# A change to a kernel

A Trainium2 kernel in raw Bass. Each change is traced through the code before it is run; then its result is given, and at the end why.

## The inputs

From the reference program:

~~~python
D_MODEL = 2048
BATCH = 1
SEQ = 512
DEPTH = 1
GRID_W = 64
HEAD_DIM = 128
MIX_WIDTH = D_MODEL
NA_WIDTH = MIX_WIDTH // 2
DA_WIDTH = MIX_WIDTH - NA_WIDTH
NA_HEADS = NA_WIDTH // HEAD_DIM
DA_HEADS = DA_WIDTH // HEAD_DIM
DA_QK_DIM = HEAD_DIM // 2
NA_WIN_ROWS_MAX = 8
NA_WIN_COLS = 16
T5_BUCKETS = 32
T5_MAX_DIST = 128
D_FF = -(-8 * D_MODEL // (3 * 256)) * 256
Q_BLOCK = 128
EPS = 1e-6
PROJ_WIDTH = 3 * NA_WIDTH + 2 * DA_HEADS * 2 * DA_QK_DIM + DA_WIDTH
kernel_name = "hybrid_na_diffattn_adaln_block"
_drawn_inputs = setup_inputs
def setup_inputs(seed: int = 0) -> dict:
    key = jax.random.key(seed)
    ks = jax.random.split(key, 20)
    f32 = jnp.float32
    D = D_MODEL
    nrm = lambda k, shape, s: jax.random.normal(k, shape, f32) * s
    return {
        "x": nrm(ks[0], (BATCH, SEQ, D), 1.0),
        "c": nrm(ks[1], (BATCH, D), 1.0),
        "w_ada": nrm(ks[2], (DEPTH, D, 6 * D), 0.5 * D ** -0.5),
        "b_ada": nrm(ks[3], (DEPTH, 6 * D), 0.01),
        "norm1_g": 1.0 + nrm(ks[4], (DEPTH, D), 0.02),
        "w_in": nrm(ks[5], (DEPTH, D, PROJ_WIDTH), D ** -0.5),
        "na_rpb": nrm(ks[6], (DEPTH, NA_HEADS, 2 * NA_WIN_ROWS_MAX - 1, 2 * NA_WIN_COLS - 1), 0.5),
        "na_out_g": 1.0 + nrm(ks[7], (DEPTH, NA_WIDTH), 0.02),
        "da_lambda": nrm(ks[8], (DEPTH, 4, DA_QK_DIM), 0.1),
        "da_subln_g": 1.0 + nrm(ks[9], (DEPTH, HEAD_DIM), 0.02),
        "t5_table": nrm(ks[10], (T5_BUCKETS, DA_HEADS), 0.5),
        "w_out": nrm(ks[11], (DEPTH, MIX_WIDTH, D), MIX_WIDTH ** -0.5),
        "norm2_g": 1.0 + nrm(ks[12], (DEPTH, D), 0.02),
        "w_gate": nrm(ks[13], (DEPTH, D, D_FF), D ** -0.5),
        "w_up": nrm(ks[14], (DEPTH, D, D_FF), D ** -0.5),
        "w_down": nrm(ks[15], (DEPTH, D_FF, D), D_FF ** -0.5),
        "final_g": 1.0 + nrm(ks[16], (D,), 0.02),
    }
def setup_inputs(seed=0):
    import zlib
    import numpy as np
    out = dict(_drawn_inputs(seed))
    spreads = {}
    factors = {'b_ada': 3.978,
     'norm1_g': 8.0,
     'na_out_g': 8.0,
     'da_lambda': 5.745,
     'da_subln_g': 8.0,
     't5_table': 2.825,
     'norm2_g': 8.0,
     'final_g': 2.906}
    for name, (base, spread) in spreads.items():
        noise = np.random.default_rng([zlib.crc32(name.encode()), seed]).standard_normal(out[name].shape)
        drawn = base * np.exp(spread * noise) if base else spread * noise
        out[name] = __import__('jax').numpy.asarray(drawn.astype(out[name].dtype))
    for name, factor in factors.items():
        out[name] = (out[name] * factor).astype(out[name].dtype)
    return out
~~~

## The kernel

This version passes the check below. Parts that the changes do not touch are left out, as marked.

~~~python
import math
from contextlib import ExitStack
import numpy as np
import concourse.bass as bass
from concourse import mybir
from concourse.alu_op_type import AluOpType as ALU
F32 = mybir.dt.float32
F32R = mybir.dt.float32r
ACT = mybir.ActivationFunctionType
AX = mybir.AxisListType
P = 128
D = 2048
S = 512
KT = D // P
QB = S // P
NH = 16
NAH = 8
GW = 64
# ... lines 19 to 24 left out
HALF = KT // 2
PW = HALF * P
DK = (6, 5)
# ... lines 28 to 39 stand in the diff
def bucket_starts():
# ... lines 41 to 44 left out
def layer(nc, x, c, w_ada, b_ada, norm1_g, w_first, w_in, rpb, na_g, lam_p, sub_g, t5, w_out, norm2_g, w_gu, w_down,
          final_g, out):
    ctx = ExitStack()
    with ctx:
        def sb(name, cols, dt=F32, parts=P):
            return ctx.enter_context(nc.sbuf_tensor(name, [parts, cols], dt))
# ... lines 51 to 56 left out
        X = sb("X", KT * S)
# ... lines 58 to 63 left out
        sq = sb("sq", 2 * S)
# ... lines 65 to 67 left out
        ones = sb("ones", P)
        ident = sb("ident", P)
        modp = sb("modp", 6 * KT * 2)
        mod = sb("mod", 6 * KT)
        st = sb("st", 8)
        bT = sb("bT", 6 * KT)
# ... lines 74 to 80 stand in the diff
        nmax = sb("nmax", 8)
        overlay = (nc.sbuf_base + 31) // 32 * 32
        att = sb("att", 8192)
        adar = sb("adar", 2 * 1024)
# ... lines 85 to 88 left out
        gate, ftile = gf[:, 0:S], gf[:, S:2 * S]
# ... lines 90 to 95 left out
        V = att[:, 13 * S:14 * S]
# ... lines 97 to 102 stand in the diff
        Pb = [bank("P0"), bank("P1")]
        Sb = [bank("S0"), bank("S1")]
        Tb = [bank("T0"), bank("T1")]
        Ob = bank("O")
        Mb = bank("M")
        raw_in = [sem(f"raw_in{i}") for i in range(RAW_A)]
        hi_done, lo_done = sem("hi_done"), sem("lo_done")
        used = sem("used")
        ada_in = [sem("ada_in0"), sem("ada_in1")]
        first_in = [sem(f"first_in{i}") for i in range(8)]
        first_dot, ada_dot, kept = sem("first_dot"), sem("ada_dot"), sem("kept")
        c_in, x_in, par_in, xb_in = sem("c_in"), [sem(f"x_in{i}") for i in range(4)], sem("par_in"), \
# ... lines 115 to 118 left out
        sq_made, sq_summed = sem("sq_made"), sem("sq_summed")
        mod1_step, n_ready, h_f = sem("mod1_step"), sem("n_ready"), sem("h_f")
        mod_ready, h_hi, h_ready = sem("mod_ready"), sem("h_hi"), sem("h_ready")
        lam_dot, lam_exp, lam_ready = sem("lam_dot"), sem("lam_exp"), sem("lam_ready")
        root_made, rstd_made = sem("root_made"), sem("rstd_made")
# ... lines 124 to 128 left out
        v_turned, v_ready = sem("v_turned"), sem("v_ready")
        pv_done, o_out = sem("pv_done"), sem("o_out")
        o_sq, o_sum, o_root, o_inv = sem("o_sq"), sem("o_sum"), sem("o_root"), sem("o_inv")
# ... lines 132 to 134 left out
        na_scaled = sem("na_scaled")
# ... lines 136 to 141 left out
        y_made, y_out = sem("y_made"), sem("y_out")
        def blocks(ap):
            return ap.rearrange("p (q t) -> p q t", t=P)
        def w_parts(slot):
            if slot < 2:
                return W_hi[:, slot * PW:slot * PW + PW], W_lo[:, slot * PW:slot * PW + PW]
            return W2_hi[:, :], W2_lo[:, :]
# ... lines 149 to 158 stand in the diff
            if not isinstance(value, int):
# ... lines 160 to 165 stand in the diff
        @block.sync
        def _(sp):
            def load(slot, src, cols):
                sp.dma_start(raw[:, slot * PW:slot * PW + cols], src).then_inc(raw_in[slot], 16)
            def load_head(p, w):
                load(w, w_in[bass.ds(6 * p + (w - 6 * FIRST), 1)].rearrange("a p n -> (a p) n"), PW)
            def load_ada(half, u):
                sp.dma_start(adar[:, half * 1024:half * 1024 + 1024],
                             w_ada[bass.ds(64 + u, 1)].rearrange("a p n -> (a p) n")).then_inc(ada_in[half], 16)
# ... lines 175 to 203 left out
            for w in (0, 1):
                sp.wait_ge(lo_done, KT - 1 + w)
                load(w, w_in[w], PW)
            sp.wait_ge(biased, 4)
            load(5, w_in[5], PW)
# ... lines 209 to 240 stand in the diff
                    for j in range(4):
                        sp.wait_ge(lo_done, n0 + 4 * f + (j - 3))
                        load(j, w_gu[bass.ds(cc * (4 * FC) + 4 * f + j, 1)].rearrange("a p n -> (a p) n"), PW)
                with sp.Fori(0, KT // 2) as m:
                    for j in range(4):
                        sp.wait_ge(lo_done, n0 + 4 * m + (4 * FC + j - 3))
                        src = w_down[bass.ds(cc * KT + 2 * m + j // 2, 1)].rearrange("a p n -> (a p) n")
                        k0 = DK[0] * P * (j % 2)
                        load(j, src[:, k0:k0 + DK[j % 2] * P], DK[j % 2] * P)
# ... lines 250 to 259 stand in the diff
                wh, wl = w[0][:, j * P:j * P + P], w[1][:, j * P:j * P + P]
# ... lines 261 to 264 left out
            def piece(n, slot, bank, src_hi, src_lo, kts, last_k, between=()):
                pe.wait_ge(lo_done, n + 1)
                for j, k in enumerate(kts):
                    if j in between:
                        between[j]()
# ... lines 270 to 276 stand in the diff
                            between[i]()
                        if b not in seen:
                            pe.wait_ge(lo_done, n1 + b + 1)
# ... lines 280 to 287 left out
            def scores(a, kind, q):
# ... lines 289 to 294 left out
                for m in range(maps):
# ... lines 296 to 299 left out
                    pe.matmul(Sb[t % 2][:, :], qs[r, q * P:q * P + P], ks[r, :], start=True, stop=True)\
# ... lines 301 to 308 stand in the diff
                tr.then_inc(v_turned, 1)
# ... lines 310 to 328 left out
            def all_sum(n_added):
                pe.wait_ge(sq_added, n_added)
                pe.matmul(Mb[:, :], ones[:, :], sqacc[:, :], start=True, stop=True).then_inc(stat_made, 1)
            def head_piece(p, w, between=()):
                piece(6 * p + (PH + w), w % 2, Pb[(w // 2) % 2], H_hi, H_lo, half_kts(w % 2), KT - 1, between)
            def step(p, a, kind, na_sum=False):
                def at(f, *args):
                    return {HALF // 2: lambda: f(a, *args)}
                scores(a, kind, 0)
                pe.wait_ge(v_out, p)
# ... lines 339 to 351 stand in the diff
                pe.wait_ge(q_out, p + 1)
# ... lines 353 to 358 stand in the diff
                    head_piece(p, 5, at(head_sum) if kind == "da" else ())
# ... lines 360 to 372 left out
                head_piece(2, 5, {0: lambda: turn_probs(1, 2), 2: lambda: turn_probs(1, 3), 5: lambda: weigh(1)})
# ... lines 374 to 380 stand in the diff
            def first_tile(k, h):
                pe.wait_ge(lo_done, k + 1)
# ... lines 383 to 397 left out
            double_step()
# ... lines 399 to 405 stand in the diff
            def mix_tile(k):
                pe.wait_ge(mix_ready_p, k + 1) if k < HALF else pe.wait_ge(mix_ready, k - HALF + 1)
            pe.wait_ge(v_out, NH)
            pe.wait_ge(k_out, NH)
# ... lines 410 to 421 left out
            def gate_up(n0, f):
                for g in range(2):
                    yield g
                    for h in range(2):
                        piece(n0 + 4 * f + (2 * g + h), h, Pb[g], H_hi, H_lo, half_kts(h), KT - 1)
# ... lines 427 to 444 left out
            with pe.Fori(1, CH) as cc:
                chunk(cc, False)
# ... lines 447 to 456 stand in the diff
                if w == 6:
                    p, w = p + 1, 0
                split(6 * p + (PH + w), w % 2, w, landings(w, p))
# ... lines 460 to 470 left out
            def take_turned(a, k):
                act.wait_ge(turned, 4 * a + (k + 1))
                act.activation(PT[k], Tb[k % 2][:, :], ACT.Copy).then_inc(turned_out, 1)
            def o_square(a):
                act.wait_ge(pv_done, a + 1)
                act.activation(sq[:, 0:S], Ob[:, :], ACT.Square).then_inc(o_sq, 1)
            def o_rooted(a):
# ... lines 478 to 483 stand in the diff
            def step(p, pkind, a, kind, na_sum=False):
                split_head(p, 1)
                exp(a, kind, 0)
                exp(a, kind, 1)
                split_head(p, 2)
                exp(a, kind, 2)
# ... lines 490 to 499 stand in the diff
                take_turned(a, 2)
# ... lines 501 to 506 stand in the diff
                        mix_high(k)
                if kind == "da":
# ... lines 509 to 514 stand in the diff
            def mix_high(k):
                act.activation(H_hi[:, k * S:k * S + S], X[:, k * S:k * S + S], ACT.Copy).then_inc(mix_hi, 1)
            def double_step():
                take_first(0, 0, Sb[0], backwards(qT), q_out, -q_scale("na"))
                take_first(0, 1, Sb[1], kT, k_out, 1.0)
                split_head(2, 1)
                take_first(0, 2, Tb[0], vT, v_out, 1.0)
# ... lines 522 to 527 stand in the diff
                exp(0, "na", 2)
# ... lines 529 to 550 left out
            for dst, src in ((bT, b_ada), (gn1, norm1_g), (gsub, sub_g), (gn2, norm2_g), (gfin, final_g), (gna, na_g)):
                act.dma_start(dst[:, :], src).then_inc(par_in, 16)
# ... lines 553 to 570 stand in the diff
            first_tile(1, 1, 16)
            with act.Fori(1, KT // 2) as i:
# ... lines 573 to 579 left out
            step(NAH, "da", NAH - 1, "na")
            with act.Fori(NAH + 1, NH - 1) as p:
# ... lines 582 to 630 stand in the diff
                n = CP * cc + MLP0 + 4 * f
                pair = isinstance(f, int) and f == 0
                if not pair:
# ... lines 634 to 642 stand in the diff
                for j in range(1, 4):
                    split_down(cc, i, j)
                if nxt:
# ... lines 646 to 652 stand in the diff
                with act.Fori(0, KT // 2 - 1) as i:
# ... lines 654 to 661 left out
        def _(dve):
            def split(n, slot, raw_slot, cols=PW):
                dve.wait_ge(hi_done, n + 1)
                hi, lo = w_parts(slot)
                dve.tensor_tensor(lo[:, 0:cols], raw[:, raw_slot * PW:raw_slot * PW + cols], hi[:, 0:cols].bitcast(F32),
                                  ALU.subtract).then_inc(lo_done, 1)
            def split_head(p, w):
                split(6 * p + (PH + w), w % 2, w % 6)
            def dot(wt, acc, count_sem):
# ... lines 671 to 680 stand in the diff
                if q == 0:
# ... lines 682 to 697 left out
            def normalise(a, kind, q):
# ... lines 699 to 719 left out
            def take_v(a):
                dve.wait_ge(v_turned, a + 1)
                dve.tensor_copy(V, Mb[:, :]).then_inc(v_ready, 1)
            def take_o(a, kind):
                dst = blocks(X[:, bass.ds(a * S, S)])
                if kind == "na":
                    dve.wait_ge(pv_done, a + 1)
                    dve.tensor_copy(dst, backwards(Ob[:, :])).then_inc(o_out, 1)
                    return
                dve.wait_ge(o_root, a - (NAH - 1))
                dve.reciprocal(rstd[:, :], root[:, :]).then_inc(o_inv, 1)
                dve.wait_ge(o_inv, a - (NAH - 1))
                dve.scalar_tensor_tensor(dst, backwards(Ob[:, :]), gsub[:, 0:1], backwards(rstd[:, :]), ALU.mult, ALU.mult)\
                    .then_inc(o_out, 1)
            def all_rstd(n):
# ... lines 735 to 788 stand in the diff
                    bias_scores(0, "na", q)
# ... lines 790 to 807 left out
            def na_scale(ks):
                for k in ks:
                    xk = X[:, k * S:k * S + S]
                    dve.scalar_tensor_tensor(xk, xk, gna[:, k:k + 1], rstd[:, :], ALU.mult, ALU.mult)\
                        .then_inc(na_scaled, 1)
            def add_mod(lo, hi, done):
                halves = modp[:, 2 * lo:2 * hi].rearrange("p (n h) -> p n h", h=2)
                dve.tensor_tensor(mod[:, lo:hi], halves[:, :, 0], halves[:, :, 1], ALU.add).then_inc(mod_ready, 1)
                dve.wait_ge(mod_ready, done + 1)
                dve.tensor_tensor(mod[:, lo:hi], mod[:, lo:hi], bT[:, lo:hi], ALU.add).then_inc(mod_ready, 1)
                dve.wait_ge(mod_ready, done + 2)
# ... lines 819 to 833 stand in the diff
                    dve.wait_ge(kept, k - 1)
                for j in range(4):
                    dve.wait_ge(first_in[4 * h + j], count)
                    dot(first[4 * h + j], 4 * h + j, first_dot)
                dve.wait_ge(first_dot, 4 * k + 4)
                dve.tensor_copy(modp[:, bass.ds(4 * k, 4)], st[:, 4 * h:4 * h + 4]).then_inc(kept, 1)
            def first_low(k, h):
                split(k, h, h, 6 * P)
                dve.wait_ge(h_hi, k + 1)
# ... lines 843 to 848 stand in the diff
                first_dots(2 * i, 0, 16 * i + 16)
                first_low(2 * i - 1, 1)
                first_dots(2 * i + 1, 1, 16 * i + 16)
# ... lines 852 to 891 stand in the diff
                dve.wait_ge(used, n_used)
                xm = X[:, bass.ds(m * S, S)]
                dve.scalar_tensor_tensor(xm, bank[:, :], mod[:, bass.ds(m + g0, 1)], xm, ALU.mult, ALU.add)\
# ... lines 895 to 930 stand in the diff
                    dve.wait_ge(mlp_ready, k - 3)
                dve.scalar_tensor_tensor(E0[k % 4], X[:, k * S:k * S + S], s2[:, k:k + 1], rstd[:, :],
                                         ALU.mult, ALU.mult).then_inc(t_made, 1)
# ... lines 934 to 940 left out
            for k in range(KT):
                if k + 2 < KT:
# ... lines 943 to 951 stand in the diff
                if not (isinstance(f, int) and f == 0):
                    for j in range(1, 4):
                        split(n + j, j % 2, j)
                split(n + 4, 0, 0, DK[0] * P if last_one else PW)
                dve.wait_ge(gated, t + 1)
                dve.wait_ge(used, n + 4)
                dve.wait_ge(mlp_ready, t + KT)
                dve.tensor_tensor(ftile, gate, Pb[1][:, :], ALU.mult).then_inc(f_made, 1)
                dve.wait_ge(f_hi, t + 1)
                dve.tensor_tensor(F_lo[:, bass.ds(f * S, S)], ftile, F_hi[:, bass.ds(f * S, S)].bitcast(F32),
                                  ALU.subtract).then_inc(mlp_ready, 1)
# ... lines 963 to 989 left out
        def _(pool):
# ... lines 991 to 1019 left out
            pool.affine_select(out=ident[:, :], in_=ident[:, :], compare_op=ALU.not_equal, fill=1.0, base=0,
# ... lines 1021 to 1033 stand in the diff
                    if n:
                        wait_before(pool, pool_passed, bias_step, 3 * a + n)
                    if n < 2:
                        part, base, sign = grid[GW * r:GW * r + GW, :, 0:GW - WIN], WIN // 2 - GW + 1, 1
                    else:
                        part, base, sign = grid[GW * r:GW * r + GW, :, WIN:GW], GW - 1 - WIN // 2 - 1, -1
                    pool.affine_select(out=part, in_=part, compare_op=ALU.is_ge, fill=fill, base=base,
# ... lines 1041 to 1046 stand in the diff
            def add_square(k, n):
                xk = X[:, bass.ds(k * S, S)]
                pool.tensor_tensor(sq[:, S:2 * S], xk, xk, ALU.mult).then_inc(pool_sq, 1)
                pool.wait_ge(pool_sq, n + 1)
                pool.tensor_tensor(sqacc[:, :], sqacc[:, :], sq[:, S:2 * S], ALU.add).then_inc(sq_added, 1)
# ... lines 1052 to 1054 left out
            def first_mod(k):
# ... lines 1056 to 1058 left out
                pair, both = modp[:, bass.ds(4 * k, 4)].rearrange("p (t h) -> p t h", h=2), mod1[:, :, bass.ds(k, 1)]
# ... lines 1060 to 1063 left out
                pool.tensor_scalar(s1[:, bass.ds(k, 1)], mod[:, bass.ds(k + KT, 1)], 1.0, gn1[:, bass.ds(k, 1)],
                                   ALU.add, ALU.mult).then_inc(mod1_step, 1)
                pool.wait_ge(mod1_step, 3 * k + 3)
                pool.wait_ge(n_ready, k + 1)
                pool.tensor_scalar(xk, xk, s1[:, bass.ds(k, 1)], mod[:, bass.ds(k, 1)], ALU.mult, ALU.add)\
                    .then_inc(h_f, 1)
# ... lines 1070 to 1081 stand in the diff
            for a in range(FIRST):
                pool.wait_ge(o_out, a + 1)
# ... lines 1084 to 1155 left out
~~~

## The check

Each version is built for the chip and then run in the instruction-level simulator with its race detector on. The run must end, and the outputs must be finite and agree with the reference within bounds. A version can fail by a data race, a semaphore race, a deadlock, NaN or inf, wrong values, a read of memory that it has not written, or a refusal by the build. The simulator fills memory that was never written with NaN and refuses most reads of bytes that still belong to an earlier tile. The race detector takes semaphore waits and drains, with what follows from them, as order. Queue order serves between TensorE's matmuls and transposes, except in the row-tile case below; on another engine it does not order a compute instruction's write after an earlier compute instruction's read, whatever the distance. It also counts as data races, when nothing orders them, two engines on one PSUM bank and 32-partition quadrant, reads included; two matmuls from different row tiles of one tiling mode into one bank and quadrant; and two Pool instructions in which different Q7 cores both read or both write the same 16 partitions, the cores being counted from each operand's start partition. A wait on an engine's compute instruction covers its earlier compute instructions. Most reads of SBUF or PSUM bytes last written under another tensor's name are refused, padding included.

## Change 1, to the kernel above

~~~diff
--- before.py
+++ after.py
@@ -28,12 +28,15 @@
 EPS = 1e-6
 LAM_INIT = 0.8 - 0.6 * math.exp(-0.3 * 0)
 BIG = 1e30
+LAG = 4
 BW = 2 * (NAH - 1) * GW
 RAW_A, RAW_B = 6, 4
 FIRST = 2
 PH = KT - 6 * FIRST
 WO0 = 6 * NH + PH
-AH = 8
+AN, AD, AO = 8, 4, 8
+ADA_D = AN * (NAH - FIRST)
+ADA_O = ADA_D + AD * (NH - NAH - 2)
 MLP0 = WO0 + 2 * KT
 CP = 4 * FC + 2 * KT
 PAD = 64
@@ -74,7 +77,7 @@
         gn1, gn2, gfin = sb("gn1", KT), sb("gn2", KT), sb("gfin", KT)
         gna, gsub = sb("gna", NAH), sb("gsub", 1)
         s1, s2 = sb("s1", KT), sb("s2", KT)
-        eps = sb("eps", 1)
+        eps, root_warm = sb("eps", 1), sb("root_warm", 1)
         lams = sb("lams", 4 * 64)
         ldot, lexp, nlam = sb("ldot", 2), sb("lexp", 2), sb("nlam", 1)
         rs, rr = sb("rs", 8), sb("rr", 8)
@@ -97,6 +100,7 @@
         bias = att[:, 14 * S:14 * S + BW]
         first = [att[:, 1024 * s:1024 * s + 1024] for s in range(8)]
         bias_of = [raw[:, 5 * PW:5 * PW + BW], gf[:, 0:BW]]
+        sq1 = [sq[:, 0:S], sq[:, S:2 * S], gate, ftile]
         qkv1 = [X[:, S * (KT - 3 + i):S * (KT - 2 + i)] for i in range(3)]
         rpb_d = nc.dram_tensor("rpb_d", [2 * PAD + NAH * RR * RC], F32, kind="Internal")
         t5_d = nc.dram_tensor("t5_d", [NAH, 1024], F32, kind="Internal")
@@ -149,10 +153,10 @@
         def landings(slot, group):
             return 16 * group + 16 * (1 - FIRST) + (16 * HALF if slot < 2 else 0)
         PAIR1 = [(b, k) for k in range(HALF) for b in range(2)]
-        PAIR2 = [(0, k) for k in range(HALF, HALF + 3)]
-        for k in range(HALF + 3, KT - 1):
-            PAIR2 += [(0, k), (1, k - 3)]
-        PAIR2 += [(1, k) for k in range(KT - 4, KT - 1)] + [(0, KT - 1), (1, KT - 1)]
+        PAIR2 = [(0, k) for k in range(HALF, HALF + LAG)]
+        for k in range(HALF + LAG, KT - 1):
+            PAIR2 += [(0, k), (1, k - LAG)]
+        PAIR2 += [(1, k) for k in range(KT - 1 - LAG, KT - 1)] + [(0, KT - 1), (1, KT - 1)]
         PAIR_SRC = (0, 2, 1, 3)
         def wait_before(eng, passed, what, value):
             eng.wait_ge(what, value)
@@ -160,6 +164,8 @@
                 eng.sem_inc(passed, 1)
         def backwards(ap):
             return blocks(ap)[:, :, ::-1]
+        def ada_of(p, kind):
+            return (AN * p - AN * (FIRST + 1), AN) if kind == "na" else (AD * p + (ADA_D - AD * (NAH + 1)), AD)
         def score_no(a, kind):
             return 4 * a if kind == "na" else 8 * a - 4 * NAH
         block = ctx.enter_context(nc.Block())
@@ -209,32 +215,39 @@
             for w in range(6):
                 sp.wait_ge(lo_done, 6 * FIRST + PH + w + 1)
                 load_head(FIRST + 1, w)
-            def head_loads(p):
-                u = AH * (p - (FIRST + 1))
-                for v in range(AH):
+            def head_loads(p, kind):
+                u, each = ada_of(p, kind)
+                for v in range(max(each, 6)):
                     if v < 6:
                         sp.wait_ge(lo_done, 6 * p + (PH + v + 1))
                         load_head(p + 1, v)
+                    if v >= each:
+                        continue
                     if v >= 2 or not isinstance(p, int):
                         sp.wait_ge(ada_dot, u + (v - 1))
                     load_ada(v % 2, u + v)
-            head_loads(FIRST + 1)
-            with sp.Fori(FIRST + 2, NH - 1) as p:
-                head_loads(p)
+            head_loads(FIRST + 1, "na")
+            with sp.Fori(FIRST + 2, NAH + 1) as p:
+                head_loads(p, "na")
+            with sp.Fori(NAH + 1, NH - 1) as p:
+                head_loads(p, "da")
             for w in range(RAW_B):
                 sp.wait_ge(lo_done, 6 * (NH - 1) + PH + w + 1)
                 load(w, w_out[PAIR_SRC[w]], PW)
-            with sp.Fori(0, 7) as i:
-                for j in range(4):
-                    sp.wait_ge(lo_done, 4 * i + (WO0 + j + 1))
-                    load(j, w_out[bass.ds(4 * i + (4 + j), 1)].rearrange("a p n -> (a p) n"), PW)
-                    sp.wait_ge(ada_dot, 4 * i + (6 * NH + j - 1))
-                    load_ada(j % 2, 4 * i + (6 * NH + j))
             for j in range(4):
-                sp.wait_ge(lo_done, MLP0 - 4 + j + 1)
-                load(j, w_gu[PAIR_SRC[j]], PW)
-                sp.wait_ge(ada_dot, 6 * NH + 28 + j - 1)
-                load_ada(j % 2, 6 * NH + 28 + j)
+                sp.wait_ge(lo_done, WO0 + j + 1)
+                load(j, w_out[4 + j], PW)
+            def out_loads(i, load_next):
+                for v in range(AO):
+                    if v < 4:
+                        sp.wait_ge(lo_done, 4 * i + (WO0 + v + 1))
+                        load_next(v)
+                    u = AO * i + (ADA_O - AO + v)
+                    sp.wait_ge(ada_dot, u - 1)
+                    load_ada(v % 2, u)
+            with sp.Fori(1, KT // 2 - 1) as i:
+                out_loads(i, lambda j: load(j, w_out[bass.ds(4 * i + (4 + j), 1)].rearrange("a p n -> (a p) n"), PW))
+            out_loads(KT // 2 - 1, lambda j: load(j, w_gu[PAIR_SRC[j]], PW))
             def mlp_loads(cc, f0):
                 n0 = CP * cc + MLP0
                 with sp.Fori(f0, FC) as f:
@@ -250,10 +263,10 @@
             mlp_loads(0, 1)
             with sp.Fori(1, CH) as cc:
                 mlp_loads(cc, 0)
-            for g in range(4):
-                sp.wait_ge(y_made, 4 * g + 4)
-                sp.dma_start(out[:, 4 * g * S:4 * (g + 1) * S], X[:, 4 * g * S:4 * (g + 1) * S]).then_inc(y_out, 16)
-            sp.wait_ge(y_out, 64)
+            for g in range(KT // 2):
+                sp.wait_ge(y_made, 2 * g + 2)
+                sp.dma_start(out[:, 2 * g * S:2 * (g + 1) * S], X[:, 2 * g * S:2 * (g + 1) * S]).then_inc(y_out, 16)
+            sp.wait_ge(y_out, 16 * KT // 2)
         @block.tensor
         def _(pe):
             def tile(bank, w, j, src_hi, src_lo, k, start, stop):
@@ -270,7 +283,7 @@
                     mm = tile(bank, w_parts(slot), j, src_hi, src_lo, k, k == 0, k == last_k)
                 mm.then_inc(used, 1)
             def pair(n, banks, ready, between1=(), between2=()):
-                for order, slots, n1, between in ((PAIR1, (0, 1), n, between1), (PAIR2, (2, 1), n + 2, between2)):
+                for order, slots, n1, between in ((PAIR1, (0, 2), n, between1), (PAIR2, (1, 2), n + 2, between2)):
                     seen = set()
                     for i, (b, k) in enumerate(order):
                         if i in between:
@@ -301,8 +314,8 @@
                         .then_inc(scored, 1)
             def turn_v(a, kind):
                 pe.wait_ge(v_out, a + 1)
-                if kind == "da":
-                    pe.wait_ge(o_out, a)
+                if kind == "da" and not (isinstance(a, int) and a == NAH):
+                    pe.wait_ge(o_root, a - NAH)
                 vs = qkv1[2] if isinstance(a, int) and a == 1 else vT
                 for k in range(QB):
                     tr = pe.transpose(Mb[:, k * P:k * P + P], vs[:, k * P:k * P + P], ident[:, :])
@@ -339,13 +352,13 @@
                 head_piece(p, 0, at(scores, kind, 1))
                 scores(a, kind, 2)
                 head_piece(p, 1, at(scores, kind, 3))
-                if na_sum:
-                    pe.wait_ge(o_root, a - NAH)
-                    all_sum(NAH)
-                    pe.wait_ge(root_made, 2)
                 turn_v(a, kind)
                 pe.wait_ge(k_out, p)
                 head_piece(p, 2)
+                if na_sum:
+                    pe.wait_ge(o_out, a)
+                    pe.wait_ge(v_ready, a + 1)
+                    all_sum(NAH)
                 turn_probs(a, 0)
                 head_piece(p, 3, at(turn_probs, 1))
                 turn_probs(a, 2)
@@ -353,6 +366,7 @@
                 head_piece(p, 4, at(turn_probs, 3))
                 weigh(a)
                 if na_sum:
+                    pe.wait_ge(root_made, 2)
                     head_piece(p, 5, {2: lambda: scores(p, kind, 0), 4: lambda: head_sum(a),
                                       7: lambda: scores(p, kind, 1)})
                 else:
@@ -374,7 +388,7 @@
             pe.wait_ge(const_ready, 2)
             for k in range(KT):
                 pe.wait_ge(sq_made, k + 1)
-                pe.matmul(Mb[:, :], ones[:, :], sq[:, (k % 2) * S:(k % 2) * S + S], start=(k == 0),
+                pe.matmul(Mb[:, :], ones[:, :], sq1[k % 4], start=(k == 0),
                           stop=(k == KT - 1)).then_inc(sq_summed, 1)
             pe.wait_ge(id_ready, 2)
             first_banks = (Sb[0], Sb[1], Tb[0], Tb[1], Ob, Pb[1])
@@ -399,7 +413,8 @@
             with pe.Fori(FIRST + 1, NAH) as p:
                 step(p, p - 1, "na")
             step(NAH, NAH - 1, "na")
-            with pe.Fori(NAH + 1, NH - 1) as p:
+            step(NAH + 1, NAH, "da")
+            with pe.Fori(NAH + 2, NH - 1) as p:
                 step(p, p - 1, "da")
             step(NH - 1, NH - 2, "da", na_sum=True)
             last = NH - 1
@@ -447,10 +462,10 @@
             all_sum(NAH + 2 * KT)
         @block.scalar
         def _(act):
-            def split(n, slot, raw_slot, count, cols=PW, slot_wait=True):
+            def split(n, slot, raw_slot, count, cols=PW, slot_free=2):
                 act.wait_ge(raw_in[raw_slot], count)
-                if slot_wait:
-                    act.wait_ge(used, n - 1)
+                if slot_free:
+                    act.wait_ge(used, n + (1 - slot_free))
                 act.activation(w_parts(slot)[0][:, 0:cols], raw[:, raw_slot * PW:raw_slot * PW + cols],
                                ACT.Copy).then_inc(hi_done, 1)
             def split_head(p, w):
@@ -478,6 +493,7 @@
                 act.wait_ge(o_sum, a - (NAH - 1))
                 act.activation(root[:, :], Mb[:, :], ACT.Sqrt, bias=eps[:, 0:1], scale=1.0 / P).then_inc(o_root, 1)
             def all_root(n, width):
+                act.activation(root_warm[:, :], eps[:, :], ACT.Sqrt)
                 act.wait_ge(stat_made, n - 1) if n > 1 else act.wait_ge(sq_summed, KT)
                 act.activation(root[:, :], Mb[:, :], ACT.Sqrt, bias=eps[:, 0:1], scale=1.0 / width)\
                     .then_inc(root_made, 1)
@@ -490,10 +506,10 @@
                 exp(a, kind, 3)
                 split_head(p, 3)
                 take_out(p, 1, Pb[0], backwards(qT), q_out, -q_scale(pkind))
+                split_head(p, 4)
+                take_turned(a, 0)
                 if na_sum:
                     all_root(2, NAH * P)
-                split_head(p, 4)
-                take_turned(a, 0)
                 take_turned(a, 1)
                 split_head(p, 5)
                 take_out(p, 3, Pb[1], kT, k_out, 1.0)
@@ -501,6 +517,7 @@
                 take_turned(a, 3)
                 split_head(p, 6)
                 if na_sum:
+                    act.wait_ge(lo_done, WO0)
                     act.wait_ge(na_scaled, NAH)
                     act.wait_ge(used, WO0 - 1)
                     for k in range(4):
@@ -509,6 +526,7 @@
                     o_square(a)
                     o_rooted(a)
                 if na_sum:
+                    split(WO0 + 1, 2, 1, landings(1, NH), slot_free=0)
                     for k in range(4, HALF):
                         mix_high(k)
                 take_out(p, 5, Pb[0], vT, v_out, 1.0)
@@ -522,6 +540,8 @@
                 take_first(1, 0, Tb[1], backwards(qkv1[0]), q_out, -q_scale("na"))
                 take_first(1, 1, Ob, qkv1[1], k_out, 1.0)
                 take_first(1, 2, Pb[1], qkv1[2], v_out, 1.0)
+                act.wait_ge(lam_dot, 2)
+                act.activation(lexp[:, :], ldot[:, :], ACT.Exp).then_inc(lam_exp, 1)
                 exp(0, "na", 0)
                 exp(0, "na", 1)
                 split_head(2, 2)
@@ -553,18 +573,16 @@
             act.dma_start(lams[:, :], lam_p.partition_broadcast(P)).then_inc(par_in, 16)
             act.wait_ge(c_in, 16)
             act.activation(csb[:, :], csb[:, :], ACT.Silu).then_inc(cs_ready, 1)
-            act.wait_ge(lam_dot, 2)
-            act.activation(lexp[:, :], ldot[:, :], ACT.Exp).then_inc(lam_exp, 1)
             for k in range(KT):
                 act.wait_ge(x_in[k // 4], 16)
-                if k >= 2:
-                    act.wait_ge(sq_summed, k - 1)
-                act.activation(sq[:, (k % 2) * S:(k % 2) * S + S], X[:, k * S:k * S + S], ACT.Square)\
+                if k >= 4:
+                    act.wait_ge(sq_summed, k - 3)
+                act.activation(sq1[k % 4], X[:, k * S:k * S + S], ACT.Square)\
                     .then_inc(sq_made, 1)
             act.wait_ge(const_ready, 3)
             all_root(1, D)
             def first_tile(k, h, count):
-                split(k, h, h, count, 6 * P, slot_wait=not isinstance(k, int))
+                split(k, h, h, count, 6 * P, slot_free=0 if isinstance(k, int) else 2)
                 act.wait_ge(h_f, k + 1)
                 act.activation(H_hi[:, bass.ds(k * S, S)], X[:, bass.ds(k * S, S)], ACT.Copy).then_inc(h_hi, 1)
             first_tile(0, 0, 16)
@@ -582,49 +600,49 @@
                 step(p, "da", p - 1, "da")
             step(NH - 1, "da", NH - 2, "da", na_sum=True)
             last = NH - 1
-            def split_out(i, j, slot=None):
+            def split_out(i, j, slot=None, slot_free=2):
                 if j == 4:
                     i, j = i + 1, 0
-                split(4 * i + (WO0 + j), j % 2 if slot is None else slot, j, landings(j, i + NH), slot_wait=slot is None)
+                split(4 * i + (WO0 + j), j % 2 if slot is None else slot, j, landings(j, i + NH),
+                      slot_free=slot_free)
             exp(last, "da", 0)
-            split_out(0, 1)
             mix_high(8)
             mix_high(9)
             exp(last, "da", 1)
+            split_out(0, 2, 1, 3)
             mix_high(10)
             mix_high(11)
             exp(last, "da", 2)
-            act.wait_ge(lo_done, WO0)
-            split_out(0, 2, 2)
             mix_high(12)
             mix_high(13)
             exp(last, "da", 3)
             act.wait_ge(o_out, NH - 1)
             mix_high(14)
-            split_out(0, 3)
             for k in range(QB):
                 take_turned(last, k)
+                if k == 0:
+                    split_out(0, 3, 2, 2)
             o_square(last)
             o_rooted(last)
+            split_out(0, 4, slot_free=4)
             act.wait_ge(o_out, NH)
             mix_high(KT - 1)
-            split_out(0, 4)
             with act.Fori(1, KT // 2) as i:
                 for j in range(1, 5):
                     split_out(i, j)
-            split_out(KT // 2, 1)
-            split_out(KT // 2, 2, 2)
+            split_out(KT // 2, 1, 2, 0)
+            split_out(KT // 2, 2, 1, 3)
             all_root(3, D)
             for k in range(KT):
                 act.wait_ge(t_made, k + 1)
                 act.activation(H_hi[:, k * S:k * S + S], E0[k % 4], ACT.Identity, bias=mod[:, 3 * KT + k:3 * KT + k + 1])\
                     .then_inc(h2_hi, 1)
                 if k == HALF + 1:
-                    split_out(KT // 2, 3)
+                    split_out(KT // 2, 3, 2)
             def mlp_group(cc, q):
                 return (CP // 4) * cc + q + (NH + KT // 2)
-            def split_gu(cc, f, j):
-                split(CP * cc + MLP0 + 4 * f + j, j % 2, j, landings(j, mlp_group(cc, f)))
+            def split_gu(cc, f, j, slot_free=2):
+                split(CP * cc + MLP0 + 4 * f + j, j % 2, j, landings(j, mlp_group(cc, f)), slot_free=slot_free)
             def split_down(cc, i, j):
                 split(CP * cc + MLP0 + 4 * i + (4 * FC + j), j % 2, j, landings(j, mlp_group(cc, i + FC)), DK[j % 2] * P)
             def gate_up(cc, f, nxt):
@@ -634,9 +652,12 @@
                     split_gu(cc, f, 1)
                     split_gu(cc, f, 2)
                     split_gu(cc, f, 3)
+                else:
+                    nxt()
                 act.wait_ge(used, n + (3 if pair else 2))
                 act.activation(gate, Pb[0][:, :], ACT.Silu).then_inc(gated, 1)
-                nxt()
+                if not pair:
+                    nxt()
                 act.wait_ge(f_made, cc * FC + f + 1)
                 act.activation(F_hi[:, bass.ds(f * S, S)], ftile, ACT.Copy).then_inc(f_hi, 1)
             def down(cc, i, nxt):
@@ -646,7 +667,7 @@
                     nxt()
             def chunk(cc, last_one, f0=0):
                 if f0:
-                    gate_up(cc, 0, lambda: split_gu(cc, 1, 0))
+                    gate_up(cc, 0, lambda: split_gu(cc, 1, 0, 4))
                 with act.Fori(f0, FC - 1) as f:
                     gate_up(cc, f, lambda: split_gu(cc, f + 1, 0))
                 gate_up(cc, FC - 1, lambda: split_down(cc, 0, 0))
@@ -671,10 +692,11 @@
                 half = acc % 2
                 dve.tensor_tensor_reduce(wt, wt, csb[:, half * 1024:half * 1024 + 1024], 1.0, 0.0, ALU.mult, ALU.add,
                                          st[:, acc:acc + 1]).then_inc(count_sem, 1)
-            def ada(p, v):
+            def ada(p, kind, v):
+                u, _ = ada_of(p, kind)
                 if v == 0:
                     dve.wait_ge(kept, p + (KT - FIRST - 1))
-                dve.wait_ge(ada_in[v % 2], 8 * AH * p + (16 * (v // 2 + 1) - 8 * AH * (FIRST + 1)))
+                dve.wait_ge(ada_in[v % 2], 8 * u + 16 * (v // 2 + 1))
                 dot(adar[:, (v % 2) * 1024:(v % 2) * 1024 + 1024], v, ada_dot)
             def bias_scores(a, kind, q):
                 maps = 1 if kind == "na" else 2
@@ -735,54 +757,83 @@
                 dve.wait_ge(root_made, n)
                 dve.reciprocal(rstd[:, :], root[:, :]).then_inc(rstd_made, 1)
                 dve.wait_ge(rstd_made, n)
-            def keep(p):
-                dve.wait_ge(ada_dot, AH * p + (AH - AH * (FIRST + 1)))
-                dve.tensor_copy(modp[:, bass.ds(AH * p + (64 - AH * (FIRST + 1)), AH)], st[:, 0:AH]).then_inc(kept, 1)
-            def step(p, a, kind, na_sum=False):
+            def keep(p, kind):
+                u, each = ada_of(p, kind)
+                dve.wait_ge(ada_dot, u + each)
+                dve.tensor_copy(modp[:, bass.ds(u + 64, each)], st[:, 0:each]).then_inc(kept, 1)
+            def na_step(p, a):
                 split_head(p, 1)
-                bias_scores(a, kind, 0)
-                bias_scores(a, kind, 1)
+                bias_scores(a, "na", 0)
+                bias_scores(a, "na", 1)
                 split_head(p, 2)
-                if kind == "da":
-                    normalise(a, kind, 0)
-                bias_scores(a, kind, 2)
-                if kind == "da":
-                    normalise(a, kind, 1)
-                bias_scores(a, kind, 3)
+                bias_scores(a, "na", 2)
+                bias_scores(a, "na", 3)
                 split_head(p, 3)
-                if kind == "na":
-                    normalise(a, kind, 0)
-                    normalise(a, kind, 1)
-                normalise(a, kind, 2)
-                normalise(a, kind, 3)
-                if na_sum:
-                    dve.wait_ge(o_out, a)
-                    all_rstd(2)
+                for q in range(QB):
+                    normalise(a, "na", q)
                 take_v(a)
-                if na_sum:
-                    split_head(p, 4)
-                    na_scale(range(0, 4))
-                    split_head(p, 5)
-                    na_scale(range(4, NAH))
-                    dve.wait_ge(na_scaled, NAH)
-                    split_head(p, 6)
-                    bias_scores(p, kind, 0)
-                    take_o(a, kind)
-                    bias_scores(p, kind, 1)
-                    return
-                ada(p, 0)
+                ada(p, "na", 0)
                 split_head(p, 4)
-                ada(p, 1)
-                ada(p, 2)
-                ada(p, 3)
+                ada(p, "na", 1)
+                ada(p, "na", 2)
+                ada(p, "na", 3)
                 split_head(p, 5)
-                ada(p, 4)
-                ada(p, 5)
+                ada(p, "na", 4)
+                ada(p, "na", 5)
                 split_head(p, 6)
-                take_o(a, kind)
-                ada(p, 6)
-                ada(p, 7)
-                keep(p)
+                take_o(a, "na")
+                ada(p, "na", 6)
+                ada(p, "na", 7)
+                keep(p, "na")
+            def da_step(p, a, o_left=True):
+                split_head(p, 1)
+                bias_scores(a, "da", 0)
+                bias_scores(a, "da", 1)
+                split_head(p, 2)
+                normalise(a, "da", 0)
+                bias_scores(a, "da", 2)
+                normalise(a, "da", 1)
+                bias_scores(a, "da", 3)
+                split_head(p, 3)
+                normalise(a, "da", 2)
+                normalise(a, "da", 3)
+                take_v(a)
+                split_head(p, 4)
+                if o_left:
+                    take_o(a - 1, "da")
+                ada(p, "da", 0)
+                split_head(p, 5)
+                ada(p, "da", 1)
+                ada(p, "da", 2)
+                split_head(p, 6)
+                ada(p, "da", 3)
+                keep(p, "da")
+            def last_step():
+                p, a = NH - 1, NH - 2
+                split_head(p, 1)
+                bias_scores(a, "da", 0)
+                bias_scores(a, "da", 1)
+                take_o(a - 1, "da")
+                split_head(p, 2)
+                normalise(a, "da", 0)
+                bias_scores(a, "da", 2)
+                normalise(a, "da", 1)
+                bias_scores(a, "da", 3)
+                split_head(p, 3)
+                normalise(a, "da", 2)
+                normalise(a, "da", 3)
+                take_v(a)
+                split_head(p, 4)
+                dve.wait_ge(o_out, a)
+                all_rstd(2)
+                split_head(p, 5)
+                na_scale(range(0, NAH))
+                dve.wait_ge(na_scaled, NAH)
+                split_head(p, 6)
+                bias_scores(p, "da", 0)
+                split(WO0 + 1, 2, 1)
+                take_o(a, "da")
+                bias_scores(p, "da", 1)
             def double_step():
                 split_head(2, 1)
                 for q in range(QB):
@@ -819,15 +870,6 @@
             dve.memset(ones[:, :], 1.0).then_inc(const_ready, 1)
             dve.memset(nmax[:, :], 0.0).then_inc(const_ready, 1)
             dve.memset(eps[:, :], EPS).then_inc(const_ready, 1)
-            dve.wait_ge(par_in, 16 * 7)
-            for m in range(2):
-                dve.tensor_tensor_reduce(lams[:, 128 * m:128 * m + 64], lams[:, 128 * m:128 * m + 64], lams[:, 128 * m + 64:128 * m + 128],
-                                         1.0, 0.0, ALU.mult, ALU.add, ldot[:, m:m + 1]).then_inc(lam_dot, 1)
-            dve.tensor_scalar(gsub[:, :], gsub[:, :], 1.0 - LAM_INIT, None, ALU.mult).then_inc(lam_dot, 1)
-            dve.wait_ge(lam_exp, 1)
-            dve.scalar_tensor_tensor(nlam[:, :], lexp[:, 1:2], LAM_INIT, lexp[:, 0:1], ALU.subtract, ALU.subtract)\
-                .then_inc(lam_ready, 1)
-            all_rstd(1)
             dve.wait_ge(cs_ready, 1)
             def first_dots(k, h, count):
                 if not isinstance(k, int):
@@ -843,6 +885,7 @@
                 dve.tensor_tensor(H_lo[:, bass.ds(k * S, S)], X[:, bass.ds(k * S, S)],
                                   H_hi[:, bass.ds(k * S, S)].bitcast(F32), ALU.subtract).then_inc(h_ready, 1)
             first_dots(0, 0, 16)
+            all_rstd(1)
             first_dots(1, 1, 16)
             first_low(0, 0)
             with dve.Fori(1, KT // 2) as i:
@@ -852,40 +895,45 @@
                 first_low(2 * i, 0)
             first_low(KT - 1, 1)
             split_head(2, 0)
+            dve.wait_ge(par_in, 16 * 7)
+            for m in range(2):
+                dve.tensor_tensor_reduce(lams[:, 128 * m:128 * m + 64], lams[:, 128 * m:128 * m + 64], lams[:, 128 * m + 64:128 * m + 128],
+                                         1.0, 0.0, ALU.mult, ALU.add, ldot[:, m:m + 1]).then_inc(lam_dot, 1)
+            dve.tensor_scalar(gsub[:, :], gsub[:, :], 1.0 - LAM_INIT, None, ALU.mult).then_inc(lam_dot, 1)
             double_step()
-            with dve.Fori(FIRST + 1, NAH) as p:
-                step(p, p - 1, "na")
-            step(NAH, NAH - 1, "na")
-            with dve.Fori(NAH + 1, NH - 1) as p:
-                step(p, p - 1, "da")
-            step(NH - 1, NH - 2, "da", na_sum=True)
+            dve.wait_ge(lam_exp, 1)
+            dve.scalar_tensor_tensor(nlam[:, :], lexp[:, 1:2], LAM_INIT, lexp[:, 0:1], ALU.subtract, ALU.subtract)\
+                .then_inc(lam_ready, 1)
+            with dve.Fori(FIRST + 1, NAH + 1) as p:
+                na_step(p, p - 1)
+            da_step(NAH + 1, NAH, False)
+            with dve.Fori(NAH + 2, NH - 1) as p:
+                da_step(p, p - 1)
+            last_step()
             last = NH - 1
             heads_kept = KT + NH - 2 - FIRST
             def mix_low(k):
                 dve.wait_ge(mix_hi, k + 1)
                 dve.tensor_tensor(H_lo[:, k * S:k * S + S], X[:, k * S:k * S + S],
                                   H_hi[:, k * S:k * S + S].bitcast(F32), ALU.subtract).then_inc(mix_ready, 1)
-            split(WO0 + 1, 1, 1)
             normalise(last, "da", 0)
             mix_low(8)
             bias_scores(last, "da", 2)
+            split(WO0 + 2, 1, 2)
             normalise(last, "da", 1)
             mix_low(9)
-            split(WO0 + 2, 2, 2)
             bias_scores(last, "da", 3)
             normalise(last, "da", 2)
             mix_low(10)
-            mix_low(11)
             normalise(last, "da", 3)
             take_v(last)
+            mix_low(11)
             mix_low(12)
             mix_low(13)
+            split(WO0 + 3, 2, 3)
             mix_low(14)
-            split(WO0 + 3, 1, 3)
             dve.wait_ge(kept, heads_kept)
-            add_mod(2 * KT, 5 * KT, 0)
-            dve.scalar_tensor_tensor(s2[:, :], mod[:, 4 * KT:5 * KT], 1.0, gn2[:, :], ALU.add, ALU.mult)\
-                .then_inc(mod_ready, 1)
+            add_mod(2 * KT, 3 * KT, 0)
             take_o(last, "da")
             mix_low(KT - 1)
             def update_x(m, bank, g0, n_used):
@@ -895,36 +943,41 @@
                     .then_inc(x_new, 1)
             for g in range(4):
                 dve.wait_ge(xb_in[g], 16)
-            def out_pair(i, is_first=False):
-                banks = (Pb[1], Pb[0]) if is_first else Tb
-                def ada_out(j):
-                    dve.wait_ge(ada_in[j % 2], 32 * i + (48 * NH + 16 * (j // 2 + 1)))
-                    dot(adar[:, (j % 2) * 1024:(j % 2) * 1024 + 1024], j, ada_dot)
+            split(WO0 + 4, 0, 0)
+            update_x(0, Pb[1], 2 * KT, WO0 + 3)
+            update_x(1, Pb[0], 2 * KT, WO0 + 4)
+            def out_pair(i):
+                def ada_out(v):
+                    dve.wait_ge(ada_in[v % 2], 8 * AO * i + (8 * (ADA_O - AO) + 16 * (v // 2 + 1)))
+                    dot(adar[:, (v % 2) * 1024:(v % 2) * 1024 + 1024], v, ada_dot)
                 n = 4 * i + WO0
-                dve.wait_ge(kept, i + heads_kept)
-                if is_first:
-                    ada_out(0)
-                    ada_out(1)
-                    update_x(2 * i, banks[0], 2 * KT, n + 3)
-                    split(n + 4, 0, 0)
-                else:
-                    split(n + 1, 1, 1)
-                    ada_out(0)
-                    split(n + 2, 0, 2)
-                    update_x(2 * i, banks[0], 2 * KT, n + 2)
-                    ada_out(1)
-                    split(n + 3, 1, 3)
-                    split(n + 4, 0, 0)
+                split(n + 1, 1, 1)
+                dve.wait_ge(kept, i + (heads_kept - 1))
+                ada_out(0)
+                ada_out(1)
+                split(n + 2, 0, 2)
+                update_x(2 * i, Tb[0], 2 * KT, n + 2)
                 ada_out(2)
-                update_x(2 * i + 1, banks[1], 2 * KT, n + 4)
                 ada_out(3)
-                dve.wait_ge(ada_dot, 4 * i + (6 * NH + 4))
-                dve.tensor_copy(modp[:, bass.ds(4 * i + (64 + 6 * NH), 4)], st[:, 0:4]).then_inc(kept, 1)
-            out_pair(0, True)
-            with dve.Fori(1, KT // 2) as i:
+                split(n + 3, 1, 3)
+                ada_out(4)
+                ada_out(5)
+                split(n + 4, 0, 0)
+                ada_out(6)
+                update_x(2 * i + 1, Tb[1], 2 * KT, n + 4)
+                ada_out(7)
+                dve.wait_ge(ada_dot, AO * i + ADA_O)
+                dve.tensor_copy(modp[:, bass.ds(AO * i + (64 + ADA_O - AO), AO)], st[:, 0:AO]).then_inc(kept, 1)
+            with dve.Fori(1, KT // 2 - 1) as i:
                 out_pair(i)
-            split(MLP0 + 1, 1, 1)
-            split(MLP0 + 2, 2, 2)
+            out_pair(KT // 2 - 1)
+            split(MLP0 + 1, 2, 1)
+            split(MLP0 + 2, 1, 2)
+            dve.wait_ge(kept, heads_kept + KT // 2 - 1)
+            add_mod(3 * KT, 6 * KT, 2)
+            dve.scalar_tensor_tensor(s2[:, :], mod[:, 4 * KT:5 * KT], 1.0, gn2[:, :], ALU.add, ALU.mult)\
+                .then_inc(mod_ready, 1)
+            dve.wait_ge(mod_ready, 5)
             all_rstd(3)
             def scaled(k):
                 if k >= 4:
@@ -943,9 +996,7 @@
                     scaled(k + 2)
                 h2_low(k)
                 if k == HALF + 1:
-                    split(MLP0 + 3, 1, 3)
-            dve.wait_ge(kept, heads_kept + KT // 2)
-            add_mod(5 * KT, 6 * KT, 3)
+                    split(MLP0 + 3, 2, 3)
             def gate_up(cc, f, last_one):
                 n = CP * cc + MLP0 + 4 * f
                 t = cc * FC + f
@@ -1021,13 +1072,17 @@
                                pattern=[[-1, P]], channel_multiplier=1).then_inc(id_ready, 1)
             pool.wait_ge(tab_out, 64)
             fill = pool.to_reg(BIG)
-            def na_bias(a):
-                grid = (bias_of[a] if isinstance(a, int) and a < FIRST else bias).rearrange("p (i c) -> p i c", c=GW)
+            def grid_of(a):
+                return (bias_of[a] if isinstance(a, int) and a < FIRST else bias).rearrange("p (i c) -> p i c", c=GW)
+            def na_bias_load(a):
+                grid = grid_of(a)
                 for r in range(2):
                     src = bass.AP(rpb_d, PAD + r * RC + WIN - GW,
                                   [[RR * RC, NAH], [1, GW], [RC, 2 * (NAH - 1)], [1, GW]])
                     pool.dma_start(grid[GW * r:GW * r + GW], src[bass.ds(a, 1)].rearrange("a p i c -> (a p) i c"))\
                         .then_inc(bias_in, 16)
+            def na_bias_mask(a):
+                grid = grid_of(a)
                 wait_before(pool, pool_passed, bias_in, 32 * a + 32)
                 for n in range(4):
                     r = n % 2
@@ -1041,6 +1096,9 @@
                                        pattern=[[0, 2 * (NAH - 1)], [sign, GW - WIN]], channel_multiplier=sign)\
                         .then_inc(bias_step if n < 3 else bias_ok, 1)
                 pool.wait_ge(bias_ok, a + 1)
+            def na_bias(a):
+                na_bias_load(a)
+                na_bias_mask(a)
             def da_bias(a):
                 src = bass.AP(t5_d, 0, [[1024, NAH], [1, P], [1, BW]])
                 pool.dma_start(bias, src[bass.ds(a - NAH, 1)].rearrange("a p u -> (a p) u")).then_inc(bias_in, 16)
@@ -1070,12 +1128,17 @@
             pool.wait_ge(id_ready, 2)
             pool.wait_ge(par_in, 16 * 7)
             pool.wait_ge(rstd_made, 1)
-            first_mod(0)
-            na_bias(0)
-            first_mod(1)
-            na_bias(1)
-            for k in range(2, KT):
+            for k in range(KT):
                 first_mod(k)
+                if k == 1:
+                    na_bias_load(0)
+                if k == 3:
+                    na_bias_mask(0)
+                if k == 4:
+                    pool.wait_ge(sq_summed, KT)
+                    na_bias_load(1)
+                if k == 6:
+                    na_bias_mask(1)
             pool.wait_ge(acc_zero, 1)
             pool.wait_ge(first_dot, 64)
             na_bias(2)
~~~

### Trace

1. Hunks in order.
 - Constants: AH is replaced by AN, AD, AO; ADA_D and ADA_O are added. With FIRST=2, NAH=8, NH=16: ADA_D=48, ADA_O=48+24=72.
 - `root_warm` is a new one-column tile. `sq1` adds `gate` and `ftile` to the two halves of `sq`.
 - PAIR2 lag goes from 3 to 4; `ada_of` is added.
 - SP: head loads are split by kind, `out_loads` carries eight ada loads per trip, and the output goes out in eight stores.
 - PE: pair slots become (0,2),(1,2); `turn_v` waits on `o_root`; `all_sum` is moved; squares come from `sq1`; a da step is peeled.
 - ACT: `slot_free`, warm sqrt, moved `all_root(2)`, split slots, the exp of lambda, and the order of `nxt()` in gate_up.
 - DVE: ada by kind, na_step, da_step, last_step, moved lambda work, mix order, out_pair with eight dots, add_mod ranges.
 - Pool: `na_bias` is split into load and mask, placed among first_mod calls.

2. Ada numbering. `ada_of(p,"na")` gives 8p-24: p=3 gives 0, p=8 gives 40 and ends at 48. For da it is 4p+12: p=9 gives 48, p=14 gives 68 and ends at 72. Output trips use 8i+64: i=1 gives 72, i=7 gives 120 and ends at 128. Rows 64+u and modp columns 64+u therefore stop at 192 = 6*KT*2. Each start is even, so half v%2 agrees with the global parity. The target 8u+16(v//2+1) for u=0, v=1 is 16, and for u=72, v=3 it is 576+32=608, which is 38 loads. Half 1 has had 38 loads exactly once load 75 lands. The numbering closes.

3. `kept`. The first phase leaves 16. Head p waits p+13: p=3 waits 16, p=14 waits 27, then leaves 28. `heads_kept` is 28. Trip i=1 waits 28, trip i=7 waits 34, and 35 follows. The later wait is heads_kept+7=35. It closes.

4. Modulation. add_mod(2KT,3KT,0) reads modp 64..95, filled by heads 3 to 6. It leaves mod_ready at 2. add_mod(3KT,6KT,2) goes to 4, s2 to 5, then `dve.wait_ge(mod_ready, 5)`. The first update_x calls need only mod columns 32..47, which are ready.

5. `sq1` and the biases. `gate` and `ftile` lie in gf, and `bias_of[1]` is gf[:,0:896]. Could Pool's DMA land while a square is read there? `pool.wait_ge(sq_summed, KT)` precedes `na_bias_load(1)`, so all 16 matmuls have finished. ACT reuses slot k%4 after sq_summed k-3, which is tile k-4. Both close.

6. Weight slots around the first output pair. WO0+1 goes to slot 2 with no `used` wait; whether W2 shares bytes with something else is in left-out lines. WO0+2 goes to slot 1 with slot_free 3: used at least WO0, so unit WO0-1 is finished. WO0+3 to slot 2 waits used WO0+2, which covers WO0+1. WO0+4 to slot 0 with slot_free 4 waits used WO0+1, which covers WO0. The PE order (0,2),(1,2) for n, n+1, n+2, n+3 agrees with these.

7. `turn_v` for da head a waits o_root a-8. ACT's increment for head a-1 is number (a-1)-7=a-8, so ACT has left Mb. In the last step `all_sum` waits o_out 14 and v_ready 15, so Mb and `root` are free of take_v and of head 13's reciprocal. DVE does take_o(13) early in last_step, ahead of anything that depends on that sum. No cycle appears there.

8. Head ada loads against DVE order. For da head p, SP's v=3 waits lo_done 6p+PH+4, i.e. split_head(p,3), before load v=3. DVE does ada(p,"da",3) after split_head(p,6). For na, load 5 follows split_head(p,5), and DVE does ada 5 after that split. Loads 6 and 7 have only ada_dot waits. These are consistent.

9. The output trips, i=1, n=WO0+4. SP order from `out_loads`, with `sp.wait_ge(lo_done, 4 * i + (WO0 + v + 1))` meaning lo_done at least n+v+1:
 - v=0: needs n+1, given by `split(WO0 + 4, 0, 0)`. Raw load, ada wait 71 (72 dots exist), then load 72.
 - v=1: needs n+2, given by DVE split(n+1). Then load 73 after ada_dot 72.
 - v=2: needs n+3, given by split(n+2). Then load 74 after ada_dot 73.
 - v=3: needs n+4, given by split(n+3). Only afterwards does SP come to `load_ada(v % 2, u)` with u=75.

10. DVE order in out_pair(1): split(n+1), ada_out(0), ada_out(1), split(n+2), update_x, ada_out(2), ada_out(3), then `split(n + 3, 1, 3)`. Does ada_out(3) need load 75? Its wait is on ada_in[1]: 64+512+32=608, and step 2 counted that as 38 loads to half 1, the 38th being u=75. Before that load there are 37, giving 592. So DVE stops at 592 of 608 and never issues split(n+3); lo_done stays at n+3 = WO0+7, and SP waits for n+4 = WO0+8 ahead of load 75.

11. Can anything else break the circle? lo_done is raised by DVE's split, whose counts match unit numbers: 16 first tiles, then head 2 starts at 6*2+PH=16, and split_head(15,6) is unit WO0. Unit n+3 is split only in out_pair(1), after ada_out(3). ada_in is raised only by SP's load_ada, which sits in SP's instruction stream after the wait. Each engine waits in its own stream order, so neither side can skip. ACT's split of n+3 raises hi_done alone. The cycle holds on every schedule, in the first trip.

12. Remaining places, briefly. The MLP gate_up change calls `nxt()` before silu for the peeled f=0; split(MLP0+4) into slot 0 with slot_free 4 waits used MLP0+1, so unit MLP0 is finished. The stores wait y_made 2g+2 and total 128 on y_out. `root_warm` is written by ACT and read by nobody; `eps` is set before, through const_ready 3.

13. Weighing. The printed counts before the output projection agree, and no unordered access was found there; W2's earlier use rests on unseen lines. The certain fault is the cycle between SP's wait on lo_done WO0+8 and DVE's wait on ada_in[1] 608 in output trip i=1. The forecast is that the run stops there with SP and DVE waiting on each other.

Verdict before the run: it deadlocks (chance of passing: 3 in 100).

### Result

The version deadlocked.

~~~text
DeadlockException: Deadlock detected!
simulate(): machine quiescent with 43 timeline(s) still parked — deadlock:
  core 0 I-2748: parked on SemWait { wait: SyncWait { sync_type: semaphore, id: 107, ant_name: Some("lo_done"), wait_mode: sem_ge_reg, wait_value: None, wait_reg: Some("PE_tmp_2745") }, receive_overhead_ns: 29 }
  core 0 I-2765: parked
~~~

## Trying a fix

Steps 9 to 11 already found it. The message, which is cut, shows a register-valued `lo_done` wait whose register is `PE_tmp_2745`; likely that is the tensor engine wanting the same missing `split(n + 3, 1, 3)`. The repair tried here raises `lo_done` before `ada_out(3)`.

~~~diff
--- before.py
+++ after.py
@@ -959,6 +959,6 @@
                 update_x(2 * i, Tb[0], 2 * KT, n + 2)
                 ada_out(2)
+                split(n + 3, 1, 3)
                 ada_out(3)
-                split(n + 3, 1, 3)
                 ada_out(4)
                 ada_out(5)
~~~

After `ada_out(2)` the split needs only ACT's unit n+3, which waits on `used` n+2 and on an earlier raw load, so it does not depend on load 75. SP then passes n+4 and loads 75. Loads 76 to 79 wait only on `ada_dot`. No count, buffer or semaphore total changes, and trip 7 uses the same body. The remaining risk is a fault behind the deadlock: the early W2 use or the later modulation, both resting partly on left-out lines. Chance of passing: 77 in 100.

The patched version passed the check.

The pass confirms that with `split(n + 3, 1, 3)` ahead of `ada_out(3)` the run ends, with no race behind the stall; the patched version was not run on a chip. The swap is a cure: it adds no wait and keeps eight dots per trip. The only change of order is that `ada_out(3)`, the dot for load 75 in trip 1, now comes after the split instead of before it. Delaying SP's v=3 `lo_done` wait past the loads would be another place, untested. The tensor engine's part was a guess at left-out lines.

## Why change 1 failed

The deciding rule is in the code: each engine meets its waits in its own stream order, so a load issued behind a wait on the consumer's progress must not be awaited before that progress is made. Before the change `ada_out(3)` came after both `split(n + 3, 1, 3)` and `split(n + 4, 0, 0)`; the first of them raises `lo_done` to the n+4 that SP awaits, and is the one that protected it. A chip would hang too, since the Trainium skill's page "Debugging Trainium Hangs" names unsatisfiable semaphore waits as a cause; not run.

The trace in hindsight. Steps 9 and 10 decided it, and step 11 closed the cycle; their counts hold when recounted. The result and the pass of the patched version agree with the cycle between `split(n + 3, 1, 3)` and `ada_out(3)`; the first trip as the place rests on the arithmetic, since the printed message gives no trip. Step 6 left W2's earlier use open because of left-out lines; the pass of the patched version settles that for the check, not for a chip. No second fault showed.

To carry over. When extra loads are interleaved on one queue behind waits on a consumer's progress, check for each load that the consumer raises the awaited count before it waits for that same load, in the first trip with real numbers.
